# A change to a kernel

A Trainium2 kernel in Tile. Each change is traced through the code before it is run; then its result is given, and at the end why.

## The inputs

From the reference program:

~~~python
D_MODEL = 1024
BATCH = 1
SEQ = 512
DEPTH = 2
GRID_W = 64
CTX_LEN = 256
N_MIXERS = 3
N_POOL_LAYERS = len(range(0, DEPTH, N_MIXERS))
N_DIFF_LAYERS = len(range(1, DEPTH, N_MIXERS))
N_NAT_LAYERS = len(range(2, DEPTH, N_MIXERS))
D_FF = ((8 * D_MODEL // 3 + 255) // 256) * 256
N_MOD = 9
POOL_WINDOWS = (2, 4, 8, 16)
POOL_GROUPS = len(POOL_WINDOWS)
POOL_GW = D_MODEL // POOL_GROUPS
DIFF_HEADS = 8
DIFF_HD = D_MODEL // DIFF_HEADS // 2
NAT_HEADS = 16
NAT_HD = D_MODEL // NAT_HEADS
NAT_WIN_ROWS = 8
NAT_WIN_COLS = 16
ROPE_THETA = 10000.0
Q_BLOCK = 128
NORM_EPS = 1e-6
kernel_name = 'hybrid_pool_diffattn_natten_macaron_dit'
_drawn_inputs = setup_inputs
def setup_inputs(seed: int = 0) -> dict:
    key = jax.random.key(seed)
    ks = jax.random.split(key, 24)
    D = D_MODEL
    def nrm(k, shape, std):
        return jax.random.normal(k, shape, jnp.float32) * std
    return {
        'x': nrm(ks[0], (BATCH, SEQ, D), 1.0),
        'c': nrm(ks[1], (BATCH, D), 1.0),
        'ctx': nrm(ks[2], (BATCH, CTX_LEN, D), 1.0),
        'c_ctx': nrm(ks[3], (D,), 1.0),
        'ada_w': nrm(ks[4], (DEPTH, D, N_MOD * D), 0.5 * D ** -0.5),
        'ada_b': nrm(ks[5], (DEPTH, N_MOD * D), 0.01),
        'norm_g': 1.0 + nrm(ks[6], (DEPTH, 3, D), 0.1),
        'ffn_w_in': nrm(ks[7], (DEPTH, 2, D, 2 * D_FF), D ** -0.5),
        'ffn_w_out': nrm(ks[8], (DEPTH, 2, D_FF, D), D_FF ** -0.5),
        'pool_w': nrm(ks[9], (N_POOL_LAYERS, POOL_GROUPS, POOL_GW, POOL_GW), POOL_GW ** -0.5),
        'pool_scale': 1.0 + nrm(ks[10], (N_POOL_LAYERS, D), 0.1),
        'diff_w_qkv': nrm(ks[11], (N_DIFF_LAYERS, D, 3 * D), D ** -0.5),
        'diff_lam': nrm(ks[12], (N_DIFF_LAYERS, 4, DIFF_HD), 0.1),
        'diff_subln_g': 1.0 + nrm(ks[13], (N_DIFF_LAYERS, 2 * DIFF_HD), 0.1),
        'diff_w_o': nrm(ks[14], (N_DIFF_LAYERS, D, D), D ** -0.5),
        'nat_w_qkv': nrm(ks[15], (N_NAT_LAYERS, D, 3 * D), D ** -0.5),
        'nat_b_qkv': nrm(ks[16], (N_NAT_LAYERS, 3 * D), 0.01),
        'nat_rpb': nrm(ks[17], (N_NAT_LAYERS, NAT_HEADS, 2 * NAT_WIN_ROWS - 1, 2 * NAT_WIN_COLS - 1), 0.1),
        'nat_w_o': nrm(ks[18], (N_NAT_LAYERS, D, D), D ** -0.5),
        'nat_b_o': nrm(ks[19], (N_NAT_LAYERS, D), 0.01),
        'final_g': 1.0 + nrm(ks[20], (D,), 0.1),
    }
def setup_inputs(seed=0):
    import zlib
    import numpy as np
    out = dict(_drawn_inputs(seed))
    spreads = {}
    factors = {'ada_b': 3.593, 'diff_lam': 4.199, 'diff_subln_g': 2.956}
    for name, (base, spread) in spreads.items():
        noise = np.random.default_rng([zlib.crc32(name.encode()), seed]).standard_normal(out[name].shape)
        drawn = base * np.exp(spread * noise) if base else spread * noise
        out[name] = __import__('jax').numpy.asarray(drawn.astype(out[name].dtype))
    for name, factor in factors.items():
        out[name] = (out[name] * factor).astype(out[name].dtype)
    return out
~~~

## The kernel

This version passes the check below. Parts that the changes do not touch are left out, as marked.

~~~python
import math
from collections import deque
from contextlib import ExitStack
import numpy as np
import concourse.bass as bass
import concourse.tile as tile
from concourse import mybir
from concourse.masks import make_identity
from concourse._compat import with_exitstack
F32 = mybir.dt.float32
F32R = mybir.dt.float32r
AF = mybir.ActivationFunctionType
# ... lines 13 to 15 left out
P = 128
D = 1024
KD = D // P
NL = 512
NC = 256
DFF = 2816
NF = DFF // P
NB = NF // 2
HEADS = 8
EPS = 1e-6
WINDOWS = (2, 4, 8, 16)
LAM_INIT = 0.8 - 0.6 * math.exp(-0.3 * 1)
PAD = 8
AHEAD = 6
RAW_AHEAD = 4
ADA_POOL = 5
UNTIL = (5, 8, 11, 16)
WO1 = 6
class Half:
    def __init__(self, name, n, segs):
        self.name, self.n, self.segs = name, n, segs
        self.acc = None
        self.rstd = None
@with_exitstack
def dit_kernel(ctx: ExitStack, tc: tile.TileContext, a: dict, out: bass.AP):
    nc = tc.nc
    base = ctx.enter_context(tc.tile_pool(name="base", bufs=1))
    wp = ctx.enter_context(tc.tile_pool(name="wp", bufs=2))
    ident = base.tile([P, P], F32, name="ident")
    make_identity(nc, ident)
    ones = base.tile([P, P], F32, name="ones")
    nc.gpsimd.memset(ones, 1.0)
    eps_t = base.tile([P, 1], F32, name="eps_t")
    nc.gpsimd.memset(eps_t, EPS)
# ... lines 50 to 55 stand in the diff
    mT = [base.tile([P, 9, KD, 2], F32, name=f"mT{l}") for l in range(2)]
    gsT = [base.tile([P, 3, KD, 2], F32, name=f"gsT{l}") for l in range(2)]
    vecT = base.tile([P, 81], F32, name="vecT")
    abT = base.tile([P, 2, 72], F32, name="abT")
    sT = base.tile([P, KD, 32], F32, name="sT")
    lam_neg = base.tile([P, 1], F32, name="lam_neg")
    subg = base.tile([P, 1], F32, name="subg")
    V_G, V_FIN, V_PS, V_SUB = 16, 64, 72, 80
    corr_cols = {}
    corr = base.tile([P, 32], F32, name="corr")
    col = 0
    for w in WINDOWS:
        left = [w / (w // 2 + t) for t in range(w // 2)]
        right = [w / (w - 1 - i) for i in range(w // 2 - 1)]
        corr_cols[w] = (col, len(left), col + len(left), len(right))
        for v in left + right:
            nc.gpsimd.memset(corr[:, col:col + 1], float(v))
            col += 1
    raw_jobs, raw_tiles, raw_left = [], {}, {}
    items, item_of, split = [], {}, {}
    state = {"raw": 0, "item": 0}
    scope = {}
    RING, RAWS = 8, {False: 3, True: 3}
# ... lines 79 to 82 left out
    def add_item(key, raws, fn, needs=None):
        for r in raws:
            raw_left[r] += 1
        item_of[key] = len(items)
# ... lines 87 to 102 left out
    def issue(upto):
        while state["item"] < min(upto, len(items)):
            n = state["item"]
            raws, fn, needs = items[n]
            if len(split) >= RING or (needs and needs not in scope):
# ... lines 108 to 111 left out
            hi = wp.tile([P, 512], F32R, name="whi", tag="whi", bufs=RING)
            lo = wp.tile([P, 512], F32R, name="wlo", tag="wlo", bufs=RING)
            nc.scalar.copy(hi, src)
            nc.vector.tensor_sub(lo, src, hi.bitcast(F32))
            split[n] = (hi, lo)
            for r in raws:
                raw_left[r] -= 1
                if raw_left[r] == 0:
                    del raw_tiles[r]
            for m in range(n + 1, min(n + 1 + RAW_AHEAD, len(items))):
                issue_raw(max(items[m][0]) + 1)
    def weights(key, keep=False, ahead=AHEAD):
        n = item_of[key]
        issue(n + 1 + ahead)
        return split[n] if keep else split.pop(n)
    def half(m):
        return lambda raws: raws[0][:, m * 512:(m + 1) * 512]
    def stemp():
        return scope["ws"].tile([P, 512], F32, name="ws", tag="ws", bufs=3)
    sums = {}
    def pre(c, which):
        def f(raws):
            g, u = raws[0], raws[1]
            g0, g1, u0, u1 = g[:, 0:512], g[:, 512:1024], u[:, 0:512], u[:, 512:1024]
            if which == "S1":
                return sums.pop((c, "S1"))
            t = stemp()
            if which == "S2":
                s1 = stemp()
                nc.gpsimd.tensor_add(s1, u0, u1)
                sums[(c, "S1")] = s1
                nc.gpsimd.tensor_sub(t, s1, g0)
                sums[(c, "S2")] = t
                return t
            if which == "S3":
                nc.gpsimd.tensor_sub(t, g0, u0)
                return t
            nc.gpsimd.tensor_sub(t, g1, sums.pop((c, "S2")))
            return t
        return f
    def plan_ffn(l, which):
        w = a["ffn_w_in"][l, which].rearrange("(k p) f -> p k f", p=P)
        wo_ = a["ffn_w_out"][l, which].rearrange("(b n p) e -> p b n e", p=P, n=2)
        raws = {}
        def load(c):
            for s in range(2):
                c0 = s * DFF + c * P
                raws[(c, s)] = raw_job(lambda t, c0=c0: nc.sync.dma_start(
                    t.rearrange("p (k f) -> p k f", k=KD), w[:, :, c0:c0 + P]))
        def product(c, names):
            for n in names:
                key = ("in", l, which, c, n)
                if n[0] == "A":
                    add_item(key, [raws[(c, int(n[1]) - 1)]], half(int(n[2]) - 1))
                else:
                    add_item(key, [raws[(c, 0)], raws[(c, 1)]], pre((l, which, c), n), "ws")
        def outs(b):
            for q in range(4):
                r = raw_job(lambda t, q=q: nc.sync.dma_start(t.rearrange("p (n e) -> p n e", n=2),
                                                             wo_[:, b, :, q * 256:(q + 1) * 256]), True)
                add_item(("out", l, which, b, q), [r], half(0), "wrs")
        if (l, which) == (0, 0):
# ... lines 174 to 177 left out
        else:
            for c in range(2):
                load(c)
                product(c, PLAIN)
# ... lines 182 to 189 left out
        outs(NB - 1)
# ... lines 191 to 196 left out
    def plan_qk(h):
        w = a["diff_w_qkv"][0].rearrange("(k p) f -> p k f", p=P)
        for s in range(2):
            c0 = s * D + h * P
            r = raw_job(lambda t, c0=c0: nc.sync.dma_start(t.rearrange("p (k f) -> p k f", k=KD),
                                                           w[:, :, c0:c0 + P]))
            for e in range(2):
                add_item(("qk", h, s, e), [r], half(e))
    PROD = {"A11": "B11", "A12": "B21", "S2": "T2", "S3": "T3", "S1": "T1", "S4": "B22", "A22": "T4"}
    ORDER = ["A11", "A12", "S2", "S3", "S1", "S4", "A22"]
    LAST = ["A11", "A12", "S2", "S3", "A22", "S1", "S4"]
    PLAIN = ["A11", "A21", "A12", "A22"]
    Y_AT = {2: 6}
    plan_ffn(0, 0)
    plan_cols(("pool",), a["pool_w"][0].rearrange("g (c p) e -> p (g c) e", p=P), KD)
# ... lines 212 to 214 left out
    for kind, m in [("v", 0), ("qk", 0), ("qk", 1), ("qk", 2), ("qk", 3), ("v", 1), ("qk", 4), ("qk", 5), ("v", 2),
# ... lines 216 to 218 left out
        else:
            plan_cols(("v", m), wqkv[:, :, 2 * D + m * 256:2 * D + (m + 1) * 256], KD)
# ... lines 221 to 227 left out
    def drain(n):
        for _ in range(n):
# ... lines 230 to 236 left out
    def derive_gs(l, i, ks):
        g0 = V_G + (l * 3 + i) * KD
        for cond in range(2):
            nc.vector.scalar_tensor_tensor(gsT[l][:, i, ks, cond], mT[l][:, 3 * i + 1, ks, cond], 1.0,
                                           vecT[:, g0:g0 + KD][:, ks], op0=ALU.add, op1=ALU.mult)
    def derive(l, v):
        m = mT[l]
        if v in (1, 4, 7):
            derive_gs(l, v // 3, slice(0, KD))
        elif v in (2, 8):
            nc.vector.tensor_scalar_mul(m[:, v], m[:, v], 0.5)
        elif v == 5 and l == 0:
            for cond in range(2):
                nc.vector.tensor_mul(m[:, v, :, cond], m[:, v, :, cond], vecT[:, V_PS:V_PS + KD])
    def ada_finish(l, v, ev, bank):
# ... lines 252 to 254 left out
        for t in range(2):
            src = tr[:, t * P:(t + 1) * P].rearrange("p (j x) -> p j x", x=32)[:, :, 0:2]
            dst = mT[l][:, v].rearrange("p (j t) c -> p t j c", t=2)[:, t]
            b = abT[:, l, v * KD:(v + 1) * KD].rearrange("p (j t) -> p t j", t=2)[:, t]
            nc.vector.tensor_tensor(dst, src, b.unsqueeze(2).to_broadcast([P, 4, 2]), op=ALU.add)
        derive(l, v)
    class Ada:
        def __init__(self, fp, bank):
# ... lines 263 to 266 left out
            self.total = self.limit = len(ada_list) * KD
        def load(self, upto):
            while ada_state["dma"] < min(upto, self.total):
                n = ada_state["dma"]
                l, v = ada_list[n // KD]
                k = n % KD
# ... lines 273 to 276 left out
        def tick(self, count):
            for _ in range(count):
                n = ada_state["mm"]
                if n >= self.limit:
                    self.flush()
                    break
                self.load(n + 2)
                k = n % KD
                if k == 0:
                    self.ps = self.bank("ada_ps")
                raw = self.raw.pop(n)
                for j in range(4):
                    nc.tensor.matmul(self.ps[32 * j:32 * (j + 1), 0:256], sT[:, k, :], raw[:, j * 256:(j + 1) * 256],
                                     start=(k == 0), stop=(k == KD - 1), tile_position=(0, 32 * j))
                ada_state["mm"] += 1
                self.load(n + 3)
                if k == 1:
                    self.flush()
                if k == KD - 1:
                    ev = tmp(self.fp)
                    nc.vector.tensor_copy(ev[:, 0:256], self.ps[:, 0:256])
                    self.pending = (n // KD, ev)
        def require(self, l, v):
            n = ada_list.index((l, v))
            while ada_state["mm"] < (n + 1) * KD:
                self.tick(1)
            if self.pending is not None and self.pending[0] == n:
                self.flush()
        def until(self, n):
            self.limit = n * KD
        def flush(self):
            if self.pending is not None:
                m, ev = self.pending
                self.pending = None
# ... lines 311 to 325 stand in the diff
            else:
                eng.tensor_add(h.acc[0], h.acc[0], dst)
    def rstd_of(pool, st, nb, count):
        rs = pool.tile([P, 8], F32, name="rs", tag="rs", bufs=2)[:, :nb]
        nc.scalar.activation(rs, st, AF.Sqrt, scale=1.0 / count, bias=eps_t)
        nc.vector.reciprocal(rs, rs)
        return rs
    def token_sums(ps, col, acc):
        for b in range(acc[0].shape[-1] // P):
            for n, t in enumerate(acc):
                nc.tensor.matmul(ps[:, col + b:col + b + 1], t[:, b * P:(b + 1) * P], ones[:, 0:1],
                                 start=(n == 0), stop=(n == len(acc) - 1))
    def diagonal(diag, rs, nb):
        nc.vector.tensor_mul(diag[:, 0:nb * P].rearrange("p (b n) -> p b n", n=P),
                             ident.unsqueeze(1).to_broadcast([P, nb, P]),
                             rs.unsqueeze(2).to_broadcast([P, nb, P]))
    def spread(diag, ps, nb):
        nc.tensor.matmul(ps[:, 0:nb * P], ones, diag[:, 0:nb * P], start=True, stop=True)
    def stat_steps(pool, bank, h, keep=True):
        nb = h.n // P
        st_ = {}
        def sums():
# ... lines 348 to 361 stand in the diff
    def norm_stat(pool, bank, h, keep=True):
        for f in stat_steps(pool, bank, h, keep):
            f()
    def scaled(pool, h, k, l, i, dst):
        for x, c0, n, cond, off in h.segs:
            nc.vector.scalar_tensor_tensor(dst[:, off:off + n], x[:, k, c0:c0 + n], gsT[l][:, i, k, cond:cond + 1],
                                           h.rstd[:, off:off + n], op0=ALU.mult, op1=ALU.mult)
    def modulated(pool, h, k, l, i, t):
        scaled(pool, h, k, l, i, t)
        for _, _, n, cond, off in h.segs:
            nc.scalar.activation(t[:, off:off + n], t[:, off:off + n], AF.Identity,
                                 bias=mT[l][:, 3 * i, k, cond:cond + 1])
    def split_into(dst, src, eng=None):
        nc.scalar.copy(dst[0], src)
        (eng or nc.vector).tensor_sub(dst[1], src, dst[0].bitcast(F32))
    def direct(pool, h, k, l, i, place, t=None):
        t = tmp(pool)[:, :h.n] if t is None else t
        scaled(pool, h, k, l, i, t)
        for seg in h.segs:
            _, _, n, cond, off = seg
            shifted(place(seg), t[:, off:off + n], mT[l][:, 3 * i, k, cond:cond + 1])
    def shifted(dst, t, sh):
        nc.scalar.activation(dst[0], t, AF.Identity, bias=sh)
        nc.vector.scalar_tensor_tensor(dst[1], t, sh, dst[0].bitcast(F32), op0=ALU.add, op1=ALU.subtract)
    def mm3(ps, whi, wlo, hi, lo, start, stop):
        nc.tensor.matmul(ps, whi, hi, start=start, stop=False)
        nc.tensor.matmul(ps, whi, lo, start=False, stop=False)
        nc.tensor.matmul(ps, wlo, hi, start=False, stop=stop)
    class FFN:
        def __init__(self, l, which, halves, fp, bank, ada=None, rate=0, spare=()):
            self.l, self.which, self.halves = l, which, halves
            self.n = halves[0].n
            self.fp, self.bank, self.ada, self.rate = fp, bank, ada, rate
            self.i = 0 if which == 0 else 2
            self.gate_v = 2 if which == 0 else 8
            self.h, self.forms, self.acc = {}, {}, {}
            self.whole, self.pair, self.spare = {}, {}, list(spare)
        def form_tiles(self, j, names):
            for pair, own in ((("B11", "B21"), True), (("B22", "T3"), True), (("T1", "T2"), False)):
                if pair[0] not in names:
                    continue
                for part in range(2):
                    if own:
                        t = hn_tile()
                    else:
                        t = self.fp.tile([P, NL + NC], F32R, name="hn2", tag="hn2", bufs=12)
                    for m, f in enumerate(pair):
                        self.forms.setdefault((f, j), []).append(t[:, m * 384:m * 384 + self.n])
            if "T4" in names:
                if j % 2 == 0:
                    self.t4 = [self.fp.tile([P, NL + NC], F32R, name="hn2", tag="hn2", bufs=12) for _ in range(2)]
                self.forms[("T4", j)] = [t[:, (j % 2) * 384:(j % 2) * 384 + self.n] for t in self.t4]
        def first_half(self, k):
            j = k % 4
            if k < 4:
                self.form_tiles(j, ("B11", "B21"))
                if j < 3:
                    t = hn_tile(F32)
                    self.whole[j], self.whole[j + 4] = t[:, 0:self.n], t[:, 384:384 + self.n]
            if j == 3:
                if self.spare:
                    self.whole[k] = self.spare.pop(0)
                elif k < 4:
                    self.whole[k] = base.tile([P, 384], F32, name="acc", tag="acc", bufs=2)[:, :self.n]
                else:
                    self.whole[k] = tmp(self.fp)[:, :self.n]
            modulated(self.fp, self.halves[0], k, self.l, self.i, self.whole[k])
            split_into(self.forms[("B11" if k < 4 else "B21", j)], self.whole[k])
        def pair_mod(self, j, pool=None):
            fp, (ha, hb), l, i = self.fp, self.halves, self.l, self.i
            t = (pool or fp).tile([P, 792], F32, name="h_hi", tag="h_hi", bufs=2)
            b12, b22 = t[:, 0:self.n], t[:, 396:396 + self.n]
            modulated(fp, hb, j, l, i, b12)
            modulated(fp, hb, j + 4, l, i, b22)
            if j not in self.whole:
                for k in (j, j + 4):
                    self.whole[k] = tmp(fp)[:, :self.n]
                    modulated(fp, ha, k, l, i, self.whole[k])
            self.pair[j] = (b12, b22)
        def pair_first(self, j, plain=False):
            F = self.forms
            b12, b22 = self.pair.pop(j)
            if plain:
                self.form_tiles(j, ("B11", "B21"))
                split_into(F[("B11", j)], self.whole[j])
                split_into(F[("B21", j)], self.whole[j + 4])
            self.form_tiles(j, ("B22", "T1", "T4"))
            t3 = tmp(self.fp)[:, :self.n]
            nc.gpsimd.tensor_sub(t3, b22, b12)
            nc.vector.tensor_sub(b12, b12, self.whole[j])
            split_into(F[("T1", j)], b12)
            split_into(F[("B22", j)], b22)
            nc.gpsimd.tensor_add(self.whole[j], self.whole[j], t3)
            split_into(F[("T3", j)], t3, nc.gpsimd)
        def pair_rest(self, j):
            t2, t21 = self.whole.pop(j), self.whole.pop(j + 4)
            nc.gpsimd.tensor_sub(t21, t2, t21)
            split_into(self.forms[("T2", j)], t2)
            split_into(self.forms[("T4", j)], t21)
        def ps_tile(self):
            return self.bank("prod")[:, :self.n]
        def product(self, c, name, ps=None, ks=range(4)):
            ps = self.ps_tile() if ps is None else ps
            key = ("in", self.l, self.which, c, name)
            hi, lo = [t.rearrange("p (k f) -> p k f", k=4) for t in weights(key, keep=ks[-1] != 3)]
            for j in ks:
                bh, bl = self.forms[(PROD[name], j)]
                mm3(ps, hi[:, j, :], lo[:, j, :], bh, bl, j == 0, j == 3)
            return ps
        def use(self, c, name, ps):
            A = self.acc.setdefault(c, {})
            fp = self.fp
            if name == "A11":
                A["t"] = tmp(fp)[:, :self.n]
                nc.scalar.copy(A["t"], ps)
            elif name == "A12":
                A["s"] = tmp(fp)[:, :self.n]
# ... lines 479 to 482 left out
            elif name == "S3":
                A["U3"] = tmp(fp)[:, :self.n]
                nc.vector.tensor_add(A["U3"], ps, A["t"])
            elif name == "S1":
                A["v"] = tmp(fp)[:, :self.n]
# ... lines 488 to 491 left out
                nc.scalar.activation(A["t"], A["t"], AF.Silu)
                if "u" in A:
                    self.hidden(c, 1, A["v"], A["t"])
            else:
                A["u"] = tmp(fp)[:, :self.n] if c == NF - 1 else A["U3"]
                nc.vector.tensor_sub(A["u"], A["U3"], ps)
                self.h[c] = self.hidden_tiles()
                self.hidden(c, 0, A["u"], A["s"])
                if "v" in A:
                    self.hidden(c, 1, A["v"], A["t"])
                    del self.acc[c]
        def hidden_tiles(self):
            return [self.fp.tile([P, 792], F32R, name=nm, tag=nm, bufs=2) for nm in ("h_hi", "h_lo")]
        def hidden(self, c, m, up, gate):
            nc.vector.tensor_mul(up, up, gate)
            split_into([t[:, m * self.n:(m + 1) * self.n] for t in self.h[c]], up)
# ... lines 508 to 533 stand in the diff
                    self.tick()
            for n in range(2):
                del self.h[2 * b + n]
# ... lines 537 to 573 stand in the diff
            for c in range(2):
                for n in PLAIN:
                    split.pop(item_of[("in", self.l, self.which, c, n)])
            for c in range(2):
                self.h[c] = self.hidden_tiles()
                for m, pss in ((0, two), (1, three)):
                    g, u = [tmp(self.fp)[:, :self.n] for _ in range(2)]
                    nc.vector.tensor_add(g, pss[(c, "A1")], kept[(c, "A1")])
                    nc.scalar.activation(g, g, AF.Silu)
                    nc.vector.tensor_add(u, pss[(c, "A2")], kept[(c, "A2")])
                    self.hidden(c, m, u, g)
        def middle(self):
            for c in range(2, NF):
                order = ORDER if c < NF - 1 else LAST
                at_ = Y_AT.get(c, 4)
                self.run(c, order[:at_])
                self.tick()
                if c % 2 == 0:
                    self.y(c // 2 - 1)
                self.run(c, order[at_:])
                self.tick(self.rate)
            if self.ada is not None:
# ... lines 596 to 605 stand in the diff
                    if m == 1 and k == 2:
                        sums, out_ = steps()
                        sums()
                    if m == 1 and k == 4:
                        out_()
                    if m == 1 and k > 4:
                        drain(2)
    def make_bank(pool, bufs=8):
        def bank(name):
            return pool.tile([P, 512], F32, name=name, tag="b", bufs=bufs)
        return bank
    stage_ps = ctx.enter_context(ExitStack())
    bank = make_bank(stage_ps.enter_context(tc.tile_pool(name="psA", bufs=1, space=PSUM)))
    stage = ctx.enter_context(ExitStack())
    fp1 = stage.enter_context(tc.tile_pool(name="fp1", bufs=1))
    class Both:
        second = None
        LATE = ("h_hi", "h_lo", "wrs", "araw")
        def tile(self, shape, dt, name, tag, bufs):
            return (self.second if tag in self.LATE else fp1).tile(shape, dt, name=name, tag=tag, bufs=bufs)
    fp = Both()
    f0 = FFN(0, 0, H768, fp, bank)
    scope["ws"] = fp
    with tc.tile_pool(name="st", bufs=1) as st:
# ... lines 630 to 640 left out
        def x_load(t):
            src = a["ctx"][0, (t - 4) * P:(t - 3) * P] if t >= 4 else a["x"][0, t * P:(t + 1) * P]
            r = [fp.tile([P, NL + NC], F32, name="hn2", tag="hn2", bufs=12)[:, 0:512] for _ in range(2)]
# ... lines 644 to 646 left out
        def x_turn(t, r):
            dst = xc if t >= 4 else xl
            c0 = (t - 4 if t >= 4 else t) * P
            for hf in range(2):
# ... lines 651 to 653 left out
                nc.vector.tensor_copy(dst[:, hf * 4:hf * 4 + 4, c0:c0 + P], tp)
# ... lines 655 to 671 left out
        def more():
            if coming:
                pend.append(ada_load(*coming.pop(0)))
        for n, h in enumerate(H768):
            for t in range(3 * n, 3 * n + 3):
                x_turn(t, xr[t])
            for k in range(KD):
                norm_square(fp, h, k, nc.gpsimd if n == 0 else nc.vector)
# ... lines 680 to 683 left out
        def ada_sum(j):
            ps = bank("ada_ps")
            for r in range(4):
                t = pend.pop(0).rearrange("p (k c e) -> p k c e", k=2, c=4)
                for kk in range(2):
                    k = 2 * r + kk
                    for m in range(4):
                        nc.tensor.matmul(ps[32 * m:32 * (m + 1), 0:P], sT[:, k, :], t[:, kk, m, :],
                                         start=(k == 0), stop=(k == KD - 1), tile_position=(0, 32 * m))
                more()
            return ps
        def ada_use(j, ps):
            ev = tmp(fp)
# ... lines 697 to 700 left out
            ks = slice(j, j + 5, 4)
            for n, v in enumerate((0, 1)):
                b = abT[:, 0, v * KD:(v + 1) * KD][:, ks]
                nc.vector.tensor_tensor(mT[0][:, v, ks, :], trv[:, 2 * n:2 * n + 2, 0:2],
                                        b.unsqueeze(2).to_broadcast([P, 2, 2]), op=ALU.add)
            derive_gs(0, 0, ks)
            f0.pair_mod(j, st)
        for h in H768:
# ... lines 709 to 711 left out
        for j in range(4):
            f0.pair_first(j, plain=True)
            f0.pair_rest(j)
            ps = ada_sum(j + 1) if j < 3 else None
            if j == 0:
                pss = {n: f0.ps_tile() for n in ORDER}
            for n in ORDER:
                f0.product(0, n, pss[n], [j])
# ... lines 720 to 727 left out
        nc.vector.reduce_sum(ls, lt, axis=AX.X)
        le = st.tile([P, 2], F32, name="le")
        nc.scalar.activation(le, ls, AF.Exp)
        nc.vector.tensor_sub(lam_neg, le[:, 1:2], le[:, 0:1])
        nc.vector.tensor_scalar_add(lam_neg, lam_neg, -LAM_INIT)
    fp2 = stage.enter_context(tc.tile_pool(name="fp2", bufs=1))
    fp.second = fp2
    scope["wrs"] = fp
    ada = Ada(fp, bank)
    f0.ada, f0.rate = ada, 1
    ada.until(UNTIL[0])
    for n in ORDER:
        f0.use(0, n, pss[n])
    for n in ORDER:
        f0.run(1, [n])
        ada.tick(1)
# ... lines 744 to 816 stand in the diff
            out_()
            if m == 0 and queue:
                for k in range(KD):
                    bg.append(lambda k=k: f.first_half(k))
        return sums, out_queue
    f1 = FFN(0, 1, H768, fp, bank, ada, 1)
# ... lines 823 to 830 stand in the diff
    drain_all()
    f2.first(lambda: lead(f2, 1))
    ada.until(UNTIL[3])
    f2.middle()
    hn = {}
    def att_half(pool, h, k):
        if k not in hn:
            hn[k] = (hn_tile(), hn_tile())
        def place(seg):
            _, c0, n, cond, _ = seg
            o = c0 + (NL if cond else 0)
            return [t[:, o:o + n] for t in hn[k]]
        direct(pool, h, k, 1, 1, place)
    def lead_att():
        sums, out_ = stat_steps(fp, bank, H768[0])
        def out_queue():
            out_()
            for k in range(KD):
                bg.append(lambda k=k: att_half(fp, H768[0], k))
        return sums, out_queue
    f2.finish(each_square, lead_att)
# ... lines 852 to 856 left out
    class Alias:
        def tile(self, shape, dt, name, tag, bufs):
            if tag == "tmp":
                return apool.tile([P, NL], dt, name=name, tag="rot", bufs=3)[:, 0:384]
            return apool.tile(shape, dt, name=name, tag=tag, bufs=bufs)
    ap = Alias()
    cos_t = apool.tile([P, NL], F32, name="cos_t")
    sin_t = apool.tile([P, NL], F32, name="sin_t")
    nc.sync.dma_start(cos_t, a["rope_cos"])
    nc.sync.dma_start(sin_t, a["rope_sin"])
    on2 = apool.tile([P, 4, NL], F32, name="on2")
    on1 = xc.rearrange("p k n -> p (k n)").rearrange("p (h n) -> p h n", n=NL)
# ... lines 869 to 873 left out
    NK = NL + NC
    NKT = NK // P
    LO_, HI_ = slice(0, 64), slice(64, 128)
    def rope(ps):
        qs = ap.tile([P, NL], F32, name="qs", tag="rot", bufs=3)
        t2 = ap.tile([P, NL], F32, name="t2", tag="rot", bufs=3)
        t1 = ap.tile([P, NL], F32, name="t1", tag="rot", bufs=3)
        nc.scalar.copy(qs, ps)
        nc.vector.tensor_mul(t1, ps, cos_t)
        nc.vector.stream_shuffle(t2, qs, swap)
# ... lines 884 to 886 left out
    def proj(ps, h, s, cols, keep=False):
        for e in range(2):
            hi, lo = [t.rearrange("p (k f) -> p k f", k=4) for t in weights(("qk", h, s, e), keep)]
            for kk in range(4):
                k = 4 * e + kk
                mm3(ps, hi[:, kk, :], lo[:, kk, :], hn[k][0][:, cols], hn[k][1][:, cols], k == 0, k == KD - 1)
    def k_split(kt, src, cols):
        k0, k1 = kt
        nc.scalar.copy(k0[LO_, cols], src[LO_])
        nc.scalar.copy(k1[HI_, cols], src[HI_])
        nc.vector.tensor_sub(k0[HI_, cols], src[LO_], k0[LO_, cols].bitcast(F32))
        nc.vector.tensor_sub(k1[LO_, cols], src[HI_], k1[HI_, cols].bitcast(F32))
    qkt = {}
    def piece_q(h):
        qt = [ap.tile([P, NL], F32R, name=f"q{n}", tag=f"q{n}", bufs=2) for n in range(3)]
        kt = [ap.tile([P, NK], F32R, name=f"k{n}", tag=f"k{n}", bufs=2) for n in range(2)]
        qkt[h] = (qt, kt)
        ps = bank("pj")
        proj(ps, h, 0, slice(0, NL))
        t1 = rope(ps)
        q0, q1, ql = qt
        nc.scalar.copy(q0[LO_], t1[LO_])
        nc.scalar.copy(q1[HI_], t1[HI_])
# ... lines 910 to 913 left out
    def piece_k(h):
        ps = bank("pj")
        proj(ps, h, 1, slice(0, NL), keep=True)
        k_split(qkt[h][1], rope(ps), slice(0, NL))
    def piece_kc(h):
        ps = bank("pj")[:, :NC]
        proj(ps, h, 1, slice(NL, NK))
        k_split(qkt[h][1], ps, slice(NL, NK))
    vt = {}
    def piece_v(p, t):
# ... lines 924 to 926 left out
        ts = slice(t * P, (t + 1) * P)
        ps = bank("pj")[:, :256]
        for k in range(KD):
            whi, wlo = [x[:, (k % 2) * 256:(k % 2 + 1) * 256]
                        for x in weights(("v", p, k // 2), keep=t != NKT - 1 or k % 2 == 0)]
            nc.tensor.matmul(ps, hn[k][0][:, ts], whi, start=(k == 0), stop=False)
            nc.tensor.matmul(ps, hn[k][0][:, ts], wlo, start=False, stop=False)
            nc.tensor.matmul(ps, hn[k][1][:, ts], whi, start=False, stop=(k == KD - 1))
        nc.scalar.copy(vt[p][0][:, t, :], ps)
        nc.vector.tensor_sub(vt[p][1][:, t, :], ps, vt[p][0][:, t, :].bitcast(F32))
    soft = {}
    def score(s, j):
        h, qt = divmod(s, 4)
        qs = slice(qt * P, (qt + 1) * P)
# ... lines 941 to 944 left out
        for half in range(2):
            ks = slice(half * 384, (half + 1) * 384)
            o = sc[:, half, 0:384]
            nc.tensor.matmul(o, q[:, qs], k[:, ks], start=True, stop=False)
            nc.tensor.matmul(o, ql[rows, qs], k[rows, ks], start=False, stop=True)
# ... lines 950 to 954 left out
        nc.scalar.activation(p.rearrange("p (s n) -> p s n", s=2), sc[:, :, 0:384], AF.Exp,
                             scale=0.125, bias=mx, accum_out=z)
# ... lines 957 to 966 left out
    def transpose(s, half):
        qt = s % 4
        if qt % 2 == 0 and half == 0:
            aT["hi"] = ap.tile([P, NKT, 256], F32R, name="aT_hi", tag="aT_hi", bufs=1)
            aT["lo"] = ap.tile([P, NKT, 256], F32R, name="aT_lo", tag="aT_lo", bufs=1)
        at = soft[s] if half == 0 else soft.pop(s)
        qs = slice((qt % 2) * P, (qt % 2 + 1) * P)
# ... lines 974 to 979 left out
        nc.vector.tensor_sub(aT["lo"][:, hs, qs], tr, aT["hi"][:, hs, qs].bitcast(F32))
    def pv(h, qh):
        vh, vl = vt[h // 2]
        es = slice((h % 2) * P, (h % 2 + 1) * P)
        ps = bank("pv")[:, :256]
# ... lines 985 to 990 left out
        ps = bank("osum")
# ... lines 992 to 1002 left out
        ps = bank("orstd")
        dg = ap.tile([P, NL], F32, name="diag", tag="rot", bufs=3)
        diagonal(dg, osum[:, 4 * h:4 * h + 4], 4)
        spread(dg, ps, 4)
        nc.vector.scalar_tensor_tensor(on(h), on(h), subg, ps, op0=ALU.mult, op1=ALU.mult)
# ... lines 1008 to 1014 left out
    def o_block(ps, key, heads, k, cols, keep):
        es = slice((k % 2) * P, (k % 2 + 1) * P)
        for n, h in enumerate(heads):
            hi, lo = [t[:, (n % 2) * 256:(n % 2 + 1) * 256][:, es]
# ... lines 1019 to 1021 left out
        ps = bank("yo")
        o_block(ps, "wo1", range(WO1), k, slice(0, NL), k % 2 == 0)
        add_o(ps, k, 0, NL)
    before, after = {}, {}
# ... lines 1026 to 1055 left out
    norm_stat(ap, bank, H768[1], keep=True)
# ... lines 1057 to 1061 left out
    bank = make_bank(pp, 4)
# ... lines 1063 to 1093 left out
    for m, h in enumerate(H512):
        c0 = h.segs[0][1]
        for k in range(KD):
# ... lines 1097 to 1100 left out
            if m == 1 and k == 3:
                steps = lead(f3, 0, keep=False)
# ... lines 1103 to 1113 left out
    fp = stage.enter_context(tc.tile_pool(name="fpC", bufs=1))
    bank = make_bank(stage.enter_context(tc.tile_pool(name="psC", bufs=1, space=PSUM)))
    scope["ws"] = scope["wrs"] = fp
    f3.fp, f3.bank = fp, bank
# ... lines 1118 to 1124 left out
    def final_k(g, k):
# ... lines 1126 to 1128 left out
        c0 = g.segs[0][1]
        nc.scalar.mul(t, xl[:, k, c0:c0 + g.n], vecT[:, V_FIN + k:V_FIN + k + 1])
        for b in range(2):
            if k % 4 == 0:
                fin[g.name][(b, k // 4)] = bank("fin")
            dst = fin[g.name][(b, k // 4)]
# ... lines 1135 to 1140 left out
        ps = bank("st")
# ... lines 1142 to 1154 left out
    def each(h, k, m):
# ... lines 1156 to 1195 left out
~~~

## The check

Each version is built for the chip and then run in the instruction-level simulator with its race detector on. The run must end, and the outputs must be finite and agree with the reference within bounds. A version can fail by a data race, a semaphore race, a deadlock, NaN or inf, wrong values, a read of memory that it has not written, or a refusal by the build. The simulator fills memory that was never written with NaN and refuses most reads of bytes that still belong to an earlier tile. Tile gives a tile its slot at its first write; tiles of one tag take their slots in the order in which the code first writes them, while other ready work may be reordered; a deadlock over slots is found when the kernel is built.

## Change 1, to the kernel above

~~~diff
--- before.py
+++ after.py
@@ -50,6 +50,7 @@
     xl = base.tile([P, KD, NL], F32, name="xl")
     xc = base.tile([P, KD, NC], F32, name="xc")
     H768 = [Half("a", 384, [(xl, 0, 384, 0, 0)]), Half("b", 384, [(xl, 384, 128, 0, 0), (xc, 0, 256, 1, 128)])]
+    HSET = [Half("l", 512, [(xl, 0, 512, 0, 0)]), Half("x", 256, [(xc, 0, 256, 1, 0)])]
     H512 = [Half("c", 256, [(xl, 0, 256, 0, 0)]), Half("d", 256, [(xl, 256, 256, 0, 0)])]
     def hn_tile(dt=F32R):
         return base.tile([P, NL + NC], dt, name="hn", tag="hn", bufs=16)
@@ -311,15 +312,18 @@
                 ada_finish(*ada_list[m], ev, self.bank)
     def tmp(pool, dt=F32):
         return pool.tile([P, 384], dt, name="tmp", tag="tmp", bufs=10)
+    def wide(pool, n):
+        return tmp(pool)[:, :n] if n <= 384 else hn_tile(F32)[:, :n]
     def squares(h, k, dst):
         for x, c0, n, _, off in h.segs:
             nc.scalar.activation(dst[:, off:off + n], x[:, k, c0:c0 + n], AF.Square)
     def norm_square(pool, h, k, eng):
         if k == 0:
-            h.acc = [base.tile([P, 384], F32, name="acc", tag="acc", bufs=2)[:, :h.n]]
+            h.acc = [base.tile([P, 384], F32, name="acc", tag="acc", bufs=2)[:, :h.n] if h.n <= 384
+                     else wide(pool, h.n)]
             squares(h, k, h.acc[0])
         else:
-            dst = tmp(pool)[:, :h.n]
+            dst = wide(pool, h.n)
             squares(h, k, dst)
             if k == KD - 1:
                 h.acc.append(dst)
@@ -348,14 +352,14 @@
             st_["ps"] = bank("st")
             token_sums(st_["ps"], 400, h.acc)
             rs = rstd_of(pool, st_["ps"][:, 400:400 + nb], nb, D)
-            st_["diag"] = tmp(pool)
+            st_["diag"] = wide(pool, h.n)
             diagonal(st_["diag"], rs, nb)
         def out_():
             ps = st_["ps"]
             spread(st_["diag"], ps, nb)
             h.rstd = ps[:, 0:h.n]
             if keep:
-                t = tmp(pool)[:, :h.n]
+                t = wide(pool, h.n)
                 nc.scalar.copy(t, h.rstd)
                 h.rstd = t
         return sums, out_
@@ -508,26 +512,25 @@
         def run(self, c, names):
             for n in names:
                 self.use(c, n, self.product(c, n))
-        def y_k(self, b, k, m):
-            h = self.halves[m]
+        def y_k(self, b, k, h, c0):
             hi, lo = [t.rearrange("p (n e) -> p n e", n=2)
                       for t in weights(("out", self.l, self.which, b, k // 2), keep=True)]
-            ps = self.bank("y")[:, :self.n]
+            ps = self.bank("y")[:, :h.n]
             es = slice((k % 2) * P, (k % 2 + 1) * P)
-            cols = slice(m * self.n, (m + 1) * self.n)
+            cols = slice(c0, c0 + h.n)
             for n in range(2):
                 hh, hl = self.h[2 * b + n]
                 mm3(ps, hi[:, n, es], lo[:, n, es], hh[:, cols], hl[:, cols], n == 0, n == 1)
-            for x, c0, n, cond, off in h.segs:
-                nc.vector.scalar_tensor_tensor(x[:, k, c0:c0 + n], ps[:, off:off + n],
+            for x, t0, n, cond, off in h.segs:
+                nc.vector.scalar_tensor_tensor(x[:, k, t0:t0 + n], ps[:, off:off + n],
                                                mT[self.l][:, self.gate_v, k, cond:cond + 1],
-                                               x[:, k, c0:c0 + n], op0=ALU.mult, op1=ALU.add)
+                                               x[:, k, t0:t0 + n], op0=ALU.mult, op1=ALU.add)
         def y(self, b):
             if self.ada is not None:
                 self.ada.require(self.l, self.gate_v)
             for k in range(KD):
                 for m in range(2):
-                    self.y_k(b, k, m)
+                    self.y_k(b, k, self.halves[m], m * self.n)
                 if k % 2 == 1:
                     split.pop(item_of[("out", self.l, self.which, b, k // 2)])
                 if k % 3 == 2:
@@ -537,37 +540,44 @@
         def tick(self, n=1):
             if self.ada is not None:
                 self.ada.tick(n)
-        def first(self, lead):
-            W = {(c, n): [t.rearrange("p (k f) -> p k f", k=4)
-                          for t in weights(("in", self.l, self.which, c, n), keep=True)]
-                 for c in range(2) for n in PLAIN}
-            part = [(c, s) for c in range(2) for s in ("A1", "A2")]
-            def block(pss, n, form, j, start, stop):
-                for c, s in part:
+        def first(self, lead, between=None):
+            W, kept, two = {}, {}, {}
+            def block(qs, pss, n, form, j, start, stop):
+                for c, s in qs:
                     hi, lo = W[(c, s + n)]
                     mm3(pss[(c, s)], hi[:, j, :], lo[:, j, :], *self.forms[(form, j)], start, stop)
-            one = {q: self.ps_tile() for q in part}
-            for j in range(4):
-                block(one, "1", "B11", j, j == 0, j == 3)
-            sums, out_ = lead()
-            sums()
-            kept = {}
-            for q in part:
-                kept[q] = tmp(self.fp)[:, :self.n]
-                nc.scalar.copy(kept[q], one[q])
-            two = {q: self.ps_tile() for q in part}
-            for j in range(4):
-                block(two, "2", "B21", j, j == 0, j == 3)
-                if j == 0:
-                    out_()
-                    self.pair_mod(0)
-                if j == 1:
-                    self.pair_mod(1)
+            part = [(c, s) for c in range(2) for s in ("A1", "A2")]
+            turns = [part] if between is None else [part[:2], part[2:]]
+            for t, qs in enumerate(turns):
+                for c in sorted({c for c, _ in qs}):
+                    for n in PLAIN:
+                        W[(c, n)] = [x.rearrange("p (k f) -> p k f", k=4)
+                                     for x in weights(("in", self.l, self.which, c, n), keep=True)]
+                one = {q: self.ps_tile() for q in qs}
+                for j in range(4):
+                    block(qs, one, "1", "B11", j, j == 0, j == 3)
+                if t == len(turns) - 1:
+                    sums, out_ = lead()
+                    sums()
+                for q in qs:
+                    kept[q] = tmp(self.fp)[:, :self.n]
+                    nc.scalar.copy(kept[q], one[q])
+                    two[q] = self.ps_tile()
+                for j in range(4):
+                    block(qs, two, "2", "B21", j, j == 0, j == 3)
+                    if t == len(turns) - 1:
+                        if j == 0:
+                            out_()
+                            self.pair_mod(0)
+                        if j == 1:
+                            self.pair_mod(1)
+                if between is not None and t == 0:
+                    between()
             three = {q: self.ps_tile() for q in part}
             for j in range(4):
                 self.pair_first(j)
-                block(three, "1", "T1", j, j == 0, False)
-                block(three, "2", "B22", j, False, j == 3)
+                block(part, three, "1", "T1", j, j == 0, False)
+                block(part, three, "2", "B22", j, False, j == 3)
                 if j < 2:
                     self.pair_mod(j + 2)
                 self.pair_rest(j)
@@ -596,10 +606,11 @@
                 while ada_state["mm"] < self.ada.limit:
                     self.tick()
                 self.ada.flush()
-        def finish(self, each, steps):
-            for m, h in enumerate(self.halves):
+        def finish(self, each, steps, halves=None):
+            halves = halves or self.halves
+            for m, h in enumerate(halves):
                 for k in range(KD):
-                    self.y_k(NB - 1, k, m)
+                    self.y_k(NB - 1, k, h, m * halves[0].n)
                     each(h, k, m)
                     if m == 1 and k % 2 == 1:
                         split.pop(item_of[("out", self.l, self.which, NB - 1, k // 2)])
@@ -744,73 +755,64 @@
     f0.middle()
     def each_square(h, k, m):
         norm_square(fp, h, k, nc.gpsimd if k < 6 else nc.vector)
-    f0.finish(each_square, lambda: stat_steps(fp, bank, H768[0]))
-    last = stat_steps(fp, bank, H768[1])
-    last[0]()
+    f0.finish(each_square, lambda: stat_steps(fp, bank, HSET[0]), HSET)
     ada.until(UNTIL[1])
-    ada.tick(4)
-    last[1]()
-    L0, C0, WID = PAD, PAD + NL + PAD, PAD + NL + PAD + NC + PAD
-    sets = [(0, L0, NL, 0), (1, C0, NC, NL)]
-    adds = [0]
+    last = stat_steps(fp, bank, HSET[1])
     dT = {}
-    def pool_diff(k):
-        w = WINDOWS[k // 2]
-        hp = fp.tile([P, 792], F32, name="hp", tag="h_hi", bufs=2)
-        for z in (0, PAD + NL, C0 + NC):
-            nc.gpsimd.memset(hp[:, z:z + PAD], 0.0)
-        for h in H768:
-            t = tmp(fp)
-            scaled(fp, h, k, 0, 1, t)
-            for x, c0, n, cond, off in h.segs:
-                o = (C0 if cond else L0) + c0
-                nc.scalar.activation(hp[:, o:o + n], t[:, off:off + n], AF.Identity,
-                                     bias=mT[0][:, 3, k, cond:cond + 1])
-        cur, width, step = hp, WID, 1
+    pads = ("h_hi", "h_lo")
+    def pool_diff(k, h):
+        w, n = WINDOWS[k // 2], h.n
+        hp = fp.tile([P, NL + NC], F32, name="hn2", tag="hn2", bufs=12)[:, 0:n + 2 * PAD]
+        nc.gpsimd.memset(hp[:, 0:PAD], 0.0)
+        nc.gpsimd.memset(hp[:, PAD + n:PAD + n + PAD], 0.0)
+        mid = hp[:, PAD:PAD + n]
+        modulated(fp, h, k, 0, 1, mid)
+        cur, width, step = hp, n + 2 * PAD, 1
         while step < w:
-            nxt_ = fp.tile([P, 792], F32, name="pa", tag="h_lo", bufs=2)
+            tag = pads[step.bit_length() % 2]
+            nxt_ = fp.tile([P, 792], F32, name=tag, tag=tag, bufs=2)
             width -= step
-            eng = nc.gpsimd if adds[0] % 3 != 2 else nc.vector
-            adds[0] += 1
-            eng.tensor_add(nxt_[:, :width], cur[:, 0:width], cur[:, step:step + width])
+            nc.gpsimd.tensor_add(nxt_[:, :width], cur[:, 0:width], cur[:, step:step + width])
             cur, step = nxt_, step * 2
         c0, nl, c1, nr = corr_cols[w]
-        dT[k] = [hn_tile(), hn_tile()]
-        for _, o, n, d0 in sets:
-            s = cur[:, o - w // 2:o - w // 2 + n]
-            nc.vector.tensor_mul(s[:, 0:nl], s[:, 0:nl], corr[:, c0:c0 + nl])
-            if nr:
-                nc.vector.tensor_mul(s[:, n - nr:n], s[:, n - nr:n], corr[:, c1:c1 + nr])
-            h = hp[:, o:o + n]
-            nc.vector.scalar_tensor_tensor(h, s, 1.0 / w, h, op0=ALU.mult, op1=ALU.subtract)
-            split_into([t[:, d0:d0 + n] for t in dT[k]], h)
-    def pool_mm(gi):
-        ws = [[t.rearrange("p (m e) -> p m e", m=2) for t in weights(("pool", gi))]]
-        hi, lo = ws[0]
+        s = cur[:, PAD - w // 2:PAD - w // 2 + n]
+        nc.vector.tensor_mul(s[:, 0:nl], s[:, 0:nl], corr[:, c0:c0 + nl])
+        if nr:
+            nc.vector.tensor_mul(s[:, n - nr:n], s[:, n - nr:n], corr[:, c1:c1 + nr])
+        nc.vector.scalar_tensor_tensor(mid, s, 1.0 / w, mid, op0=ALU.mult, op1=ALU.subtract)
+        if n > NC:
+            d = [hn_tile()[:, 0:n] for _ in range(2)]
+        else:
+            t = fp.tile([P, NL + NC], F32R, name="hn2", tag="hn2", bufs=12)
+            d = [t[:, 0:n], t[:, n:2 * n]]
+        split_into(d, mid)
+        dT[(k, h.name)] = d
+    def pool_mm(gi, h, then):
+        x, _, n, cond, _ = h.segs[0]
+        hi, lo = [t.rearrange("p (m e) -> p m e", m=2) for t in weights(("pool", gi), keep=True)]
         for eh in range(2):
             k = 2 * gi + eh
             es = slice(eh * P, (eh + 1) * P)
-            for cond, o, n, d0 in sets:
-                x = xc if cond else xl
-                ps = bank("yp")[:, :n]
-                for cc in range(2):
-                    dh, dl = [t[:, d0:d0 + n] for t in dT[2 * gi + cc]]
-                    mm3(ps, hi[:, cc, es], lo[:, cc, es], dh, dl, cc == 0, cc == 1)
-                nc.vector.scalar_tensor_tensor(x[:, k, :], ps, mT[0][:, 5, k, cond:cond + 1], x[:, k, :],
-                                               op0=ALU.mult, op1=ALU.add)
-            for h in H768:
-                norm_square(fp, h, k, nc.vector)
+            ps = bank("yp")[:, :n]
+            for cc in range(2):
+                dh, dl = dT[(2 * gi + cc, h.name)]
+                mm3(ps, hi[:, cc, es], lo[:, cc, es], dh, dl, cc == 0, cc == 1)
+            nc.vector.scalar_tensor_tensor(x[:, k, :], ps, mT[0][:, 5, k, cond:cond + 1], x[:, k, :],
+                                           op0=ALU.mult, op1=ALU.add)
+            norm_square(fp, then, k, nc.vector)
         for k in (2 * gi, 2 * gi + 1):
-            del dT[k]
+            del dT[(k, h.name)]
     for k in range(2):
-        pool_diff(k)
+        pool_diff(k, HSET[0])
+    last[0]()
+    ada.tick(4)
+    last[1]()
     for gi in range(4):
         if gi < 3:
-            pool_diff(2 * gi + 2)
-            pool_diff(2 * gi + 3)
+            pool_diff(2 * gi + 2, HSET[0])
+            pool_diff(2 * gi + 3, HSET[0])
         ada.tick(ADA_POOL)
-        pool_mm(gi)
-    ada.tick(UNTIL[1] * KD)
+        pool_mm(gi, HSET[0], H768[0])
     def lead(f, m, keep=True, queue=True):
         sums, out_ = stat_steps(f.fp, f.bank, f.halves[m], keep)
         def out_queue():
@@ -823,8 +825,15 @@
     for f in lead(f1, 0):
         f()
     drain_all()
-    f1.first(lambda: lead(f1, 1))
-    ada.until(UNTIL[2])
+    for k in range(KD):
+        pool_diff(k, HSET[1])
+    ada.tick(ADA_POOL)
+    def rest_of_pool():
+        for gi in range(4):
+            pool_mm(gi, HSET[1], H768[1])
+            split.pop(item_of[("pool", gi)])
+        ada.tick(UNTIL[1] * KD)
+    f1.first(lambda: lead(f1, 1), rest_of_pool)
     f1.middle()
     f2 = FFN(1, 0, H768, fp, bank, ada, 1)
     f1.finish(each_square, lambda: lead(f2, 0))
~~~

### Trace

1. Hunks in order.
- H50 adds `HSET`: "l" (512 columns of xl) and "x" (256 of xc).
- H311 adds `wide`, which takes an `hn` slot when n > 384, and `norm_square` uses it.
- H348: the diagonal and the kept rstd go through `wide`.
- H508: `y_k` takes a half and a column start.
- H537: `first` can run in two turns with `between`.
- H596: `finish` takes other halves.
- H744: the pool runs per set; tags hn, hn2, h_hi, h_lo, tmp, acc and the calls to `ada` move.
- H823: x's `pool_diff` calls precede `f1.first`, `rest_of_pool` is passed in, and `ada.until(UNTIL[2])` is gone.

2. Does `y_k` with HSET read the right hidden columns? The hidden tile holds half a at 0:384 and half b at 384:768, and b is xl 384:512 then xc 0:256. So 0:512 is xl and 512:768 is xc. `m * halves[0].n` gives 0 and 512. The output is 512 fp32, one whole 2 KiB bank, which the Trainium skill's PSUM page allows for one matmul.

3. Does `spread` with nb=4 destroy the statistic? `token_sums` writes columns 400:404, and `rstd_of` reads them into `rs`. Then `diagonal` reads `rs`, and `spread` reads the diagonal and writes 0:512. The write therefore follows the read through data, and the matmul groups of `token_sums` are closed by then. Nothing later reads 400:404 as a sum.

4. hn slots (16). In `f0.finish` all forms of f0 have had their last product. l's statistics need the accumulator, the squares, a diagonal and the rstd. In the l pool, `dT` for four k takes 8, plus the rstd: 9. After `drain_all`, f1 holds 8 form tiles and 3 `whole` tiles: 11. In `first`, each `pair_first` adds 2 and each `pair_rest` for j<3 frees 1: 13, 14, 15, 16. The peak is exactly 16 and fits.

5. hn2 slots (12). x takes one tile per k for `d`, so 8, plus a live `hp`. The forms T1, T2 and T4 are first written in `pair_first`, after `between` has used the last `dT`. They need 12 then, all free. acc has 2 slots: `whole[3]` and the accumulator of H768[1], which fits. tmp in turn 1 holds four `kept`, `whole[7]`, a diagonal and an rstd, below 10.

6. Window sums, w=2: `hp` is 528 wide for l and step 1 leaves 527; s starts at 7. For w=8: steps 1, 2, 4 use tags h_lo, h_hi, h_lo, width 521, s at 4:516. For w=16: width 513, s at 0:512. Both pads are memset; the highest index read is 526 or less. For x, width 272 leaves 257, and s is 0:256. The two halves of the hn2 tile for `d`, 0:256 and 256:512, do not meet.

7. Weights ring of 8. The pool's four splits stay kept. Turn 0 of `first` takes the four PLAIN items of c=0: 8 in `split`. `between` uses the pool's four and pops them, then turn 1 takes c=1's four. The count reaches 8 and never needs a ninth. Whether other items stand between pool and FFN lies in left-out lines.

8. PSUM, 8 banks. Turn 0: `one` 2, `two` 2, and `yp` in `between`. Turn 1: `two` of c=0, `one` 2, `st`, `two` 2 more. `one` and `st` end before `three` takes 4, so 8. An open `ada_ps` would make 9; `ada.tick(UNTIL[1] * KD)` inside `between` stops at the limit with that bank flushed.

9. The ada count. `f0.middle` ends at `limit` 5*8 = 40. Then `ada.tick(4)` gives 44, and four times `ada.tick(ADA_POOL)` gives 64 = UNTIL[1]*8. So the modulation items up to index 7 have had their matmuls before `lead(f1, 0)`; the pending last one is flushed by the next tick. Items (0,6) and (0,7), which f1's `first_half` needs, must be among those 8.

10. Who raises the limit afterwards? Before, `ada.until(UNTIL[2])` stood before `f1.middle()` and set 88. In the new text the only calls in view are UNTIL[0], UNTIL[1] and UNTIL[3], the last after `f2.first`. So in `f1.middle` the limit is still 64. `tick` does `if n >= self.limit: self.flush(); break`, and n is 64. The closing loop `while ada_state["mm"] < self.ada.limit` does not run. No item past index 7 is produced during f1.

11. Which items does f2 need, and when? `f1.finish(each_square, lambda: lead(f2, 0))` queues `f.first_half(k)`, and `drain(2)` and `drain_all()` run it. With l=1, i=0, `scaled` reads `gsT[1][:, 0, k, cond:cond + 1]`, and the bias reads `mT[1][:, 0, k, ...]`. `gsT[1]` at i=0 is written only by `derive_gs` from `derive(1, 1)`, which needs item (1,1). `mT[1][:, 0]` needs item (1,0).

12. Can both be within the first 8? The contents of `ada_list` are left out, yet UNTIL ends at 16, which is 18 modulation vectors less (0,0) and (0,1), made separately. Layer 0 then owns seven items, v = 2 to 8. f0, the pool and f1's first halves consume v = 2 to 7 by this point. f1's `y` calls `require(0, 8)`, so (0,8) must also be below index 8; otherwise `while ada_state["mm"] < (n + 1) * KD` would tick for ever at the limit. Seven of the eight places are taken, so at most one of (1,0) and (1,1) exists.

13. In the plain order index 7 is (1,0) and index 8 is (1,1). The former limit of 11 covered (1,1) before `f1.finish`; 64 does not. So `scaled` for f2 reads `gsT[1]` when nothing has written any part of it. The later ticks in `f2.middle`, after `until(UNTIL[3])`, write it after that read in program order, so no dependency repairs it.

14. Ranking. The slot, bank, ring and index questions closed as counted. The missing limit is certain on every schedule: the read of `gsT[1]` in `first_half` of f2 comes before its write. It would be met as a read of unwritten memory; NaN would only follow from it. An endless `require` is the alternative if the hidden list is ordered otherwise. Forecast: the version fails on a read of never-written bytes.

Verdict before the run: it reads memory that it has not written, or goes out of bounds (chance of passing: 4 in 100).

### Result

The version read memory that it had not written, or went out of bounds.

~~~text
RuntimeError: Attempt to read data for sbuf tensor mT1_73 (id: 12) accessed memory that's uninitialized
~~~

## Trying a fix

Step 10 found the fault. The message's `mT1_73` is likely `mT[1]`, read as the bias in step 11, so index 7 is likely (1,1), not (1,0) as step 13 supposed. Repair must raise the limit to `UNTIL[2]` before `f1.middle()`, whose closing loop then fills and flushes.

~~~diff
--- before.py
+++ after.py
@@ -835,4 +835,5 @@
         ada.tick(UNTIL[1] * KD)
     f1.first(lambda: lead(f1, 1), rest_of_pool)
+    ada.until(UNTIL[2])
     f1.middle()
     f2 = FFN(1, 0, H768, fp, bank, ada, 1)
~~~

With the limit at 88, `f1.middle` produces indices 8 to 10 and flushes the last before `f1.finish` queues the first halves of f2. Both vectors for l=1, i=0 are then written before they are read, as before the change. The ticks again take `ada_ps` banks and raw loads inside `f1.middle`, whose text is unchanged. What remains is a race or a wrong value that the early stop hid; the counted indices make that unlikely. Chance of passing: 88 in 100.

The patched version passed the check.

The pass confirms that the limit `UNTIL[2]`, set before `f1.middle()`, cures the fault; the patched version was not run on a chip. The order of index 7 and after stays a guess at left-out lines, since a limit of 88 serves either order. The patch restores the deleted call, at the cost of no other part of the change. The hunks were tested together, so none is proven alone.

## Why change 1 failed

The rule comes from the code and the message: bytes read as a bias must be written before they are read, and a producer that stops at its limit writes nothing further. Before the change, `ada.until(UNTIL[2])` stood between `f1.first` and `f1.middle()` and protected the read of `mT[1][:, 0]` that step 11 names. A chip would be harmed too (not run): the read precedes its write in program order, so the bias would be whatever SBUF held.

The trace in hindsight. Steps 10 and 11 decided it. Step 13, "index 7 is (1,0) and index 8 is (1,1)", is likely false, as is its "reads `gsT[1]` when nothing has written any part of it" and step 14's repeat: a missing `gsT[1]` would likely have been met first, through `t`, in `scaled`. Step 13's "64 does not" falls with them: with (1,1) at index 7 the limit of 64 covers (1,1) and leaves out (1,0). Step 6, "the highest index read is 526 or less", is false: `cur[:, step:step + width]` with step 1 and width 527 reaches 527, still inside 528. Step 5's "The forms T1, T2 and T4 are first written in `pair_first`" is false for T2 and T4: `pair_rest` writes them, T2 in the tile that T1 opened in `pair_first`. Both writes still come after `between`, so the count of 12 stands. Step 12 reasoned about the left-out `ada_list`; the run got past `require(0, 8)`, which agrees with it. The patched version's pass settles the slot, ring and bank doubts of steps 4, 5, 7 and 8 for the check only.

To carry over. When a change moves or deletes code around a producer that has a limit, list each limit-raising call the diff deletes, and compute the limit and the count at the next consumer; a producer that stops silently at its limit leaves later tiles unwritten.
